# A change to a kernel

A Trainium2 kernel in Tile. Each change is traced through the code before it is run; then its result is given, and at the end why.

## The inputs

From the reference program:

~~~python
D_MODEL = 1024
BATCH = 1
SEQ = 256
DEPTH = 2
GRID_W = 64
CTX_LEN = 256
MIX_WIDTH = D_MODEL
FNET_WIDTH = MIX_WIDTH // 2
FNET_GROUPS = 4
FNET_GROUP_DIM = FNET_WIDTH // FNET_GROUPS
GLA_WIDTH = MIX_WIDTH - FNET_WIDTH
GLA_HEADS = 4
GLA_DV = GLA_WIDTH // GLA_HEADS
GLA_DK = GLA_DV // 2
GLA_QK = GLA_HEADS * GLA_DK
GATE_RANK = 16
GATE_NORMALIZER = 16.0
GLA_CHUNK = 64
D_FF = 2816
N_EXPERTS = 8
TOP_K = 2
EXPERT_FF = 3584
N_DENSE = (DEPTH + 1) // 2
N_MOE = DEPTH // 2
EPS = 1e-6
SPLIT_POINTS = (FNET_WIDTH,
                FNET_WIDTH + GLA_QK,
                FNET_WIDTH + 2 * GLA_QK,
                FNET_WIDTH + 2 * GLA_QK + GLA_WIDTH,
                FNET_WIDTH + 2 * GLA_QK + 2 * GLA_WIDTH,
                FNET_WIDTH + 2 * GLA_QK + 2 * GLA_WIDTH + GATE_RANK)
IN_WIDTH = FNET_WIDTH + 2 * GLA_QK + 2 * GLA_WIDTH + 2 * GATE_RANK
kernel_name = 'hybrid_fnet_gla_moe_dit'
_drawn_inputs = setup_inputs
def setup_inputs(seed: int = 0) -> dict:
    key = jax.random.key(seed)
    ks = jax.random.split(key, 26)
    nrm = lambda k, shape, s: jax.random.normal(k, shape, jnp.float32) * s
    D = D_MODEL
    return {
        'x': nrm(ks[0], (BATCH, SEQ, D), 1.0),
        'c': nrm(ks[1], (BATCH, D), 1.0),
        'ctx': nrm(ks[2], (BATCH, CTX_LEN, D), 1.0),
        'c_ctx': nrm(ks[3], (D,), 1.0),
        'w_mod': nrm(ks[4], (DEPTH, D, 6 * D), 0.5 * D ** -0.5),
        'b_mod': nrm(ks[5], (DEPTH, 6 * D), 0.02),
        'norm_mix_w': 1.0 + nrm(ks[6], (DEPTH, D), 0.02),
        'norm_ffn_w': 1.0 + nrm(ks[7], (DEPTH, D), 0.02),
        'w_in': nrm(ks[8], (DEPTH, D, IN_WIDTH), D ** -0.5),
        'w_gate_f': nrm(ks[9], (DEPTH, GATE_RANK, GLA_QK), GATE_RANK ** -0.5),
        'b_gate_f': nrm(ks[10], (DEPTH, GLA_QK), 0.5),
        'w_gate_b': nrm(ks[11], (DEPTH, GATE_RANK, GLA_QK), GATE_RANK ** -0.5),
        'b_gate_b': nrm(ks[12], (DEPTH, GLA_QK), 0.5),
        'gla_norm_w': 1.0 + nrm(ks[13], (DEPTH, GLA_DV), 0.02),
        'w_out': nrm(ks[14], (DEPTH, MIX_WIDTH, D), MIX_WIDTH ** -0.5),
        'ffn_w1': nrm(ks[15], (N_DENSE, D, D_FF), D ** -0.5),
        'ffn_w3': nrm(ks[16], (N_DENSE, D, D_FF), D ** -0.5),
        'ffn_w2': nrm(ks[17], (N_DENSE, D_FF, D), D_FF ** -0.5),
        'router_w': nrm(ks[18], (N_MOE, D, N_EXPERTS), D ** -0.5),
        'moe_w1': nrm(ks[19], (N_MOE, N_EXPERTS, D, EXPERT_FF), D ** -0.5),
        'moe_w3': nrm(ks[20], (N_MOE, N_EXPERTS, D, EXPERT_FF), D ** -0.5),
        'moe_w2': nrm(ks[21], (N_MOE, N_EXPERTS, EXPERT_FF, D), EXPERT_FF ** -0.5),
        'final_norm_w': 1.0 + nrm(ks[22], (D,), 0.02),
    }
def setup_inputs(seed=0):
    import zlib
    import numpy as np
    out = dict(_drawn_inputs(seed))
    spreads = {}
    factors = {'norm_mix_w': 4.62, 'norm_ffn_w': 3.311, 'gla_norm_w': 8.0, 'final_norm_w': 2.83}
    for name, (base, spread) in spreads.items():
        noise = np.random.default_rng([zlib.crc32(name.encode()), seed]).standard_normal(out[name].shape)
        drawn = base * np.exp(spread * noise) if base else spread * noise
        out[name] = __import__('jax').numpy.asarray(drawn.astype(out[name].dtype))
    for name, factor in factors.items():
        out[name] = (out[name] * factor).astype(out[name].dtype)
    return out
~~~

## The kernel

This version passes the check below. Parts that the changes do not touch are left out, as marked.

~~~python
import math
from contextlib import ExitStack
import numpy as np
import concourse.bass as bass
import concourse.tile as tile
from concourse import mybir
from concourse._compat import with_exitstack
F32 = mybir.dt.float32
F32R = mybir.dt.float32r
BF = mybir.dt.bfloat16
I32 = mybir.dt.int32
U32 = mybir.dt.uint32
AF = mybir.ActivationFunctionType
OP = mybir.AluOpType
PSUM = bass.MemoryType.PSUM
D = 1024
L = 256
KB = 8
DFF = 2816
NFB = DFF // 128
NE = 8
EFF = 3584
EPS = 1e-6
LEVELS = [1, 2, 4, 8, 16, 32, 64]
NRM, NHM, NLM, AHI, ALO = 12, 3, 2, 2, 1
LATER = 250
MA = 2
NHB = 4
TURNS = (128, 64, 128, 64, 128, 64, 128, 64)
LONG, SHORT = iter((0, 1, 2, 3)), iter((4, 5, 6, 7))
RANKS = [next(LONG) if n == 128 else next(SHORT) for n in TURNS]
CHUNKS = [(0, 1024), (1024, 1024), (2048, 1024), (3072, 512)]
U0, Q0, K0, V0, G0, L0 = 0, 512, 768, 1024, 1536, 2048
def host_consts():
    i = np.arange(128)
    ident = np.eye(128)
    tri1 = i[:, None] <= i[None, :]
    sq = np.stack([ident, np.ones((128, 128)), tri1], 1)
    masks = []
    for h in LEVELS:
        m = ((i[:, None] // (2 * h)) == (i[None, :] // (2 * h))) & ((i[:, None] // h) != (i[None, :] // h))
        masks.append(m)
    masks = np.stack(masks, 1).astype(np.int32)
    l = np.arange(L)
    ang = 2 * np.pi * ((l[:, None] * l[None, :]) % L) / L
# ... lines 46 to 60 left out
def hybrid_kernel(ctx: ExitStack, tc: tile.TileContext, a: dict, out: bass.AP, dbg=None, upto="end"):
# ... lines 62 to 66 left out
    consts = ctx.enter_context(tc.tile_pool(name="consts", bufs=1))
# ... lines 68 to 87 left out
    def place_of(x, n, keep=False):
        if x in places:
            make, again = places[x].pop(0)
            if again and not keep:
                places[x].append((make, again - 1))
# ... lines 93 to 111 left out
    def split_unit(u, place=None):
        raw, shape = u
        with tc.high_priority():
            hi, lo = place or (place_of("hi", raw.shape[1]), place_of("lo", raw.shape[1]))
            ins = nc.scalar.activation(hi, raw, AF.Copy).ins
            behind(ins, W.pop("after", None))
            if place is None:
                W["last"] = ins
            nc.vector.tensor_tensor(lo, raw, hi.bitcast(F32), op=OP.subtract)
        return [x.rearrange("p (a b) -> p a b", a=shape[0]) for x in (hi, lo)]
    def wsrc(w2d, r0, nb, c0, cols):
        return w2d[r0:r0 + nb * 128, c0:c0 + cols].rearrange("(k p) c -> p k c", p=128)
    def mm3(ps, lh, ll, rh, rl, start, stop):
        nc.tensor.matmul(ps, lh, rh, start=start, stop=False)
        nc.tensor.matmul(ps, lh, rl, start=False, stop=False)
        nc.tensor.matmul(ps, ll, rh, start=False, stop=stop)
# ... lines 128 to 132 left out
    class InOrder:
        def __init__(self, engine):
            self.engine, self.last = engine, None
        def __getattr__(self, name):
            def call(*args, **kw):
                r = getattr(self.engine, name)(*args, **kw)
                behind(r.ins, self.last)
                self.last = r.ins
                return r
            return call
    dv, av = InOrder(nc.vector), InOrder(nc.scalar)
# ... lines 144 to 150 left out
    def table_act(dst, src, func, **kw):
# ... lines 152 to 154 left out
        tables["users"].append(ins)
    def table_av(dst, src, func):
        table_for(func)
        ins = av.activation(dst, src, func).ins
        behind(ins, tables["load"])
        tables["users"].append(ins)
    cols = consts.tile([128, 56], F32, name="cols")
    nc.scalar.dma_start(cols, a["k_cols"])
# ... lines 163 to 168 left out
    ident, ones, tri1 = (sqc[:, j, :] for j in range(3))
# ... lines 170 to 178 left out
    pcol = cols[:, 16:50]
    cs = consts.tile([128, 16], F32, name="cs")
# ... lines 181 to 192 left out
    for s in range(2):
        xs = mx0.tile([128, 2, D], F32, name="xs", tag=("ul", "gs")[s])
        for t in range(2):
            xin.append(xs[:, t, :])
    def rstd_of(ss, pool, first=None):
        y = pool.tile([128, 1], F32, name="rsy", tag="rsy", bufs=4)
        v = pool.tile([128, 1], F32, name="rsv", tag="rsv", bufs=4)
        bias = epsc if first is None else first
        table_act(y, ss, AF.Ln, scale=1.0 / D, bias=bias)
        nc.vector.scalar_tensor_tensor(v, ss, 1.0 / D, bias, op0=OP.mult, op1=OP.add)
        table_act(y, y, AF.Exp, scale=-0.5)
        nc.vector.scalar_tensor_tensor(v, y, v, y, op0=OP.mult, op1=OP.mult)
        nc.vector.tensor_scalar(v, v, -0.5, 1.5, op0=OP.mult, op1=OP.add)
        nc.vector.tensor_mul(y, y, v)
        return y
    def rstd_newton(ss, first, pool, i):
        v, w, y, t = (pool.tile([128, 1], F32, name=f"rn{j}", tag=f"rn{j}{i}") for j in range(4))
        nc.vector.scalar_tensor_tensor(v, ss, 1.0 / D, first, op0=OP.mult, op1=OP.add)
        nc.vector.tensor_scalar(t.bitcast(I32), v.bitcast(I32), 1, None, op0=OP.logical_shift_right)
        nc.vector.tensor_scalar(w, v, -0.5, None, op0=OP.mult)
        nc.vector.tensor_scalar(y.bitcast(I32), t.bitcast(I32), -1.0, float(0x5F3759DF), op0=OP.mult, op1=OP.add)
        yield
        for _ in range(3):
            nc.vector.scalar_tensor_tensor(t, y, w, y, op0=OP.mult, op1=OP.mult)
            yield
            nc.vector.scalar_tensor_tensor(y, t, 1.5, y, op0=OP.add, op1=OP.mult)
            yield
        yield y
    def norm_tile(xt, pool, bufs=2, junk=None):
        ss = cA.tile([128, 1], F32, name="ss", tag="ss", bufs=4)
        xn = xt if junk is not None else pool.tile([128, D], F32, name="xn", tag="xn", bufs=bufs)
        nc.scalar.activation(xn if junk is None else junk, xt, AF.Square, accum_out=ss)
        y = rstd_of(ss, cA)
        nc.vector.tensor_scalar(xn, xt, y, None, op0=OP.mult)
        return xn
    def h_steps(xns, blks, acol, bcol, pool, tr, h32tag, off=0, mix=(0, 1)):
        for k2 in range(4):
            ps = tr([128, 512]).rearrange("p (j t) -> p j t", j=2)
            for j in range(2):
                kb = 2 * k2 + j
                for t in range(2):
                    nc.tensor.transpose(ps[:, j, t * 128:(t + 1) * 128],
                                        xns[t][:, kb * 128:(kb + 1) * 128], ident)
            for j in range(2):
# ... lines 237 to 242 left out
                if mix[kb % len(mix)]:
                    W["act"] = nc.scalar.activation(hi, ps[:, j, :], AF.Identity, scale=ak, bias=bk).ins
                    nc.vector.tensor_scalar(h32, ps[:, j, :], ak, bk, op0=OP.mult, op1=OP.add)
                else:
                    nc.scalar.activation(h32, ps[:, j, :], AF.Identity, scale=ak, bias=bk)
                    nc.scalar.activation(hi, h32, AF.Copy)
                W["dve"] = nc.vector.tensor_tensor(lo, h32, hi.bitcast(F32), op=OP.subtract).ins
            yield
    with tc.high_priority():
        table_act(cs, cols[:, 0:16], AF.Silu)
        nc.vector.tensor_copy(cst[:, :, 0:2], cs.rearrange("p (x k) -> p k x", x=2))
    nc.vector.tensor_copy(sel, ident.rearrange("p (c q) -> p c q", c=4)[:, :, 0:2])
# ... lines 255 to 264 left out
    for kb in range(KB):
# ... lines 266 to 276 left out
        if 0 < kb < 7:
            nc.tensor.matmul(idle, ident, raw[:, 0:512], start=True, stop=True)
    with tc.high_priority():
        nc.scalar.activation(rows[:, 0:256], mps[:, 0:256], AF.Copy)
# ... lines 281 to 287 left out
    def acols(l, which, mc, x):
        o = (0 if which == 0 else 16) + l * 8
        ac = modp.tile([128, 8], F32, name=f"ac{l}{which}{x}")
        nc.vector.scalar_tensor_tensor(ac, mc[:, x, 8:16], 1.0, pcol[:, o:o + 8], op0=OP.add, op1=OP.mult)
# ... lines 292 to 301 left out
    def x_steps():
# ... lines 303 to 308 left out
        yield from h_first[1]
    if "h" in dbg:
        for kb in range(KB):
# ... lines 312 to 321 left out
    def mod_chunk(l, col, n_src, rows_out=None, cols_out=None):
        accs = []
        for x in range(n_src):
            acc = spot(10 + x)
            nc.gpsimd.memset(acc, 0.0)
            nc.scalar.dma_start(acc[0:1, :], a["b_mod"][l:l + 1, col:col + 512])
            accs.append(acc)
        for q in range(4):
            raw, _ = load_unit(wsrc(a["w_mod"][l], q * 256, 2, col, 512), (2, 512), ring="mraw")
            rv = raw.rearrange("p (a b) -> p a b", a=2)
            for k in range(2):
                kb = q * 2 + k
                for x in range(n_src):
                    with later(LATER):
                        nc.vector.scalar_tensor_tensor(accs[x], rv[:, k, :], cs[:, x * 8 + kb:x * 8 + kb + 1],
                                                       accs[x], op0=OP.mult, op1=OP.add)
            yield
        for x in range(n_src):
            ps = small([128, 512])
            if rows_out is not None:
                nc.tensor.matmul(ps, ones, accs[x], start=True, stop=True)
                nc.scalar.activation(rows_out[x], ps, AF.Copy)
            else:
                for j in range(4):
                    nc.tensor.matmul(ps[:, j:j + 1], accs[x][:, j * 128:(j + 1) * 128], ones[:, 0:1],
                                     start=True, stop=True)
                nc.vector.tensor_copy(cols_out[x], ps[:, 0:4])
    gcol = modp.tile([128, 8], F32, name="gcol")
    def g_mod(l, which, n_src):
        col = (2 if which == 1 else 5) * D
        if (l, which) == (1, 2):
            for hh in range(2):
                yield from mod_chunk(l, col + hh * 512, n_src, cols_out=[gcol[:, hh * 4:(hh + 1) * 4]])
# ... lines 355 to 357 left out
        for hh in range(2):
            yield from mod_chunk(l, col + hh * 512, n_src,
                                 rows_out=[g[:, hh * 512:(hh + 1) * 512] for g in gp[l, which]])
    def s_mod(l, which, n_src):
        mc = modp.tile([128, 2, 16], F32, name="modc", tag="modc", bufs=2)
        modc[l, which] = mc
        for ch in range(4):
            yield from mod_chunk(l, (0 if which == 0 else 3) * D + ch * 512, n_src,
# ... lines 366 to 373 left out
    def gate_weights(l, his, los):
        turn["mraw"] = 2
        raw = load_unit(wsrc(a["w_in"][l], 0, 8, L0, 32), (8, 32), ring="mraw")[0].rearrange("p (k d c) -> p k d c", k=8, d=2)
        for i in range(2):
# ... lines 378 to 380 left out
            flat = gin[i].rearrange("p k g c -> p (k g c)")
            with tc.high_priority():
                nc.scalar.activation(his[i], flat, AF.Copy)
                nc.vector.tensor_tensor(los[i], flat, his[i].bitcast(F32), op=OP.subtract)
        return [[x.rearrange("p (k c) -> p k c", k=4) for x in part] for part in (his, los)]
    def mixer(l, hb, mx, mxe, psp, cat, wl, h_next, mods):
        first = l == 0
        seqs = (0, 1) if first else (1,)
        coff = 0 if first else 256
# ... lines 390 to 393 left out
        def block(name, n, dt, tag=None):
            if first or n > 2:
# ... lines 396 to 405 left out
        def feat(c0, ncol, s0, sink):
            n = 512 - s0 * 256
            nb = ncol // 128
            ps = [psp.tile([128, 512], F32, name="mm", tag="mm", bufs=4) for _ in range(nb)]
            for qd in range(2):
                hi, lo = split_unit(load_unit(wsrc(w, qd * 512, 4, c0, ncol), (4, ncol)))
                for c in range(nb):
# ... lines 413 to 419 left out
        def gates_keys(seqs=(0, 1)):
# ... lines 421 to 423 left out
            if first:
                pull(h_next, 1)
            for s in range(2):
# ... lines 427 to 435 left out
                nc.scalar.activation(lfl[:, ts], ps[0][:, ts], AF.Identity, bias=cols[:, 50:51])
                for c in range(2):
                    for i in (0, nch[s] - 1):
                        nc.scalar.activation(ch[s][:, i, c * 256:(c + 1) * 256], ps[1 + c][:, ts], AF.Copy)
        def tok(c0, tiles, sink):
# ... lines 441 to 443 left out
            for qd in range(4):
                hi, lo = split_unit(load_unit(wsrc(w, qd * 256, 2, c0, 512), (2, 512)))
# ... lines 446 to 474 left out
        def pick(s, rows, i, o, n, h, step):
            base = ch[s][rows, i, o:o + 1]
            return bass.AP(tensor=base.tensor, offset=base.offset,
                           ap=[list(base.ap[0]), [2 * h, n // (2 * h)], [step * 512 + h, 2], [1, h]])
# ... lines 479 to 485 left out
        def gla():
# ... lines 487 to 490 left out
            for i in range(4):
# ... lines 492 to 495 left out
                table_act(t1, t1, AF.Exp, scale=-1.0)
                table_act(t1, t1, AF.Ln, bias=1.0)
                nc.vector.scalar_tensor_tensor(t1, z, 0.0, t1, op0=OP.min, op1=OP.subtract)
                for s in range(2):
                    table_act(eb[s][:, dr, c * 256:(c + 1) * 256], t1[:, s * 256:(s + 1) * 256], AF.Exp,
                              scale=1.0 / 16)
# ... lines 502 to 507 left out
            for s in seqs:
# ... lines 509 to 513 left out
                for r in range(2):
                    nc.scalar.activation(A[s][r], P[r], AF.Copy, scale=2.0)
            yield
            for lv, h in enumerate(LEVELS):
                for s in range(2):
                    if s in seqs:
                        km = kms.pop() if kms else mx.tile([128, 512], F32, name="km", tag="km", bufs=2)
                        nc.scalar.activation(km, pick(s, slice(0, 128), 0, 0, 512, h, 3), AF.Copy)
# ... lines 522 to 528 left out
            def between(s):
# ... lines 530 to 532 left out
                for r in range(2):
                    nc.scalar.activation(X[s][r], P[r], AF.Copy)
            if first:
# ... lines 536 to 539 left out
            for dr in range(2):
                tp = bank()
                for c in range(2):
                    for t in range(2):
                        o = (c * 2 + t) * 128
                        nc.tensor.transpose(tp[:, o:o + 128], ch[0][:, dr * (nch[0] - 1), c * 256 + t * 128:c * 256 + (t + 1) * 128],
                                            ident)
                nc.scalar.activation(kt[dr].rearrange("p c t x -> p (c t x)"), tp, AF.Copy)
# ... lines 548 to 672 left out
        for c0 in range(2):
# ... lines 674 to 690 left out
    def w_out(l, cat, seqs, psp, resid, gx, tmp, coff, half, step=None, last=None):
# ... lines 692 to 699 left out
        def add(ps, s, t, hh):
# ... lines 701 to 735 left out
        if kb not in cats:
# ... lines 737 to 757 left out
        for kb in range(8):
# ... lines 759 to 764 left out
    rxp = tc.alloc_tile_pool(name="rx", bufs=1, side="right", reuse_waits="tile")
# ... lines 766 to 768 left out
        some = [hbp.tile([128, 2, 512], F32R, name="hbk") for _ in range(4)]
# ... lines 770 to 774 left out
    ff = tc.alloc_tile_pool(name="ff", bufs=1, side="right", reuse_waits="tile")
# ... lines 776 to 780 left out
    class Norms:
# ... lines 782 to 785 left out
        def half(self, t, hh):
# ... lines 787 to 803 left out
        def step(self):
# ... lines 805 to 817 left out
        for kb in range(8):
# ... lines 819 to 838 left out
    before = rt[:, 0:64].rearrange("p (e f) -> p e f", e=8)
# ... lines 840 to 856 left out
        for kb in range(KB):
            mm3(p[:, ts], w[0][:, kb, :], w[1][:, kb, :], h2[kb][:, 0, ts], h2[kb][:, 1, ts], kb == 0, kb == KB - 1)
    def gated(p1, p3):
        sil = ff.tile([128, 512], F32, name="sil", tag="sil", bufs=2)
# ... lines 861 to 867 left out
    for gi, (f0, nf) in enumerate(groups):
        hT = []
        first = []
        if gi == 0:
            first = [(up_weights(f, n), up_bank()) for f, n in ((0, "ffn_w1"), (0, "ffn_w3"), (1, "ffn_w1"))]
# ... lines 873 to 888 left out
        last = gi == 2
        if last:
# ... lines 891 to 896 left out
            AXM = acols(1, 1, modc[1, 1], 0)
# ... lines 898 to 903 left out
        for tiles in (((0, 1), (2, 3)) if last else ((0, 1, 2, 3),)):
# ... lines 905 to 939 left out
    ps1 = tc.alloc_tile_pool(name="ps1", bufs=1, space=PSUM, reuse_waits="tile")
# ... lines 941 to 943 left out
    def cat1(kb):
        if kb not in cats1:
            pair = hbp.tile([128, 2, 2, 256], F32R, name="hbk")
            k0 = kb - kb % 2
            cats1.update({k0: pair[:, 0], k0 + 1: pair[:, 1]})
# ... lines 949 to 952 left out
    mixer(1, h1, mx1, mxe, ps1, cat1, wl1, n1.gens.pop(), iter(()))
# ... lines 954 to 957 left out
    def logits(t, hh):
        if hh == 0:
            lgp[t] = small(None)[:, :NE]
        ps = small(None)
        for j in range(4):
            c0 = hh * 512 + j * 128
            nc.tensor.transpose(ps[:, j * 128:(j + 1) * 128], resid[t][:, c0:c0 + 128], ident)
        xT = mx1e()
        nc.scalar.activation(xT, ps, AF.Copy)
# ... lines 967 to 970 left out
        if hh:
            VEC[0].scalar_tensor_tensor(lg[:, t - 2, :], lgp[t], nM.ys[t], lgb, op0=OP.mult, op1=OP.add)
# ... lines 973 to 976 left out
    oh0 = rxp.tile([128, 2, 128], F32, name="oh", tag="oh0")
    g0 = []
    def one_hot(oh, e, t):
        return VEC[0].tensor_scalar(oh[:, t], iota, pm[:, t, e:e + 1], nM.ys[2 + t],
                                op0=OP.is_equal, op1=OP.mult)
    def route(t):
# ... lines 983 to 990 left out
        dv.tensor_reduce(rank[:, t], c1, axis=mybir.AxisListType.X, op=OP.add)
# ... lines 992 to 998 left out
    def gather_first(t):
        if t == 0:
            g0.extend(ps1.tile([128, 512], F32, name="g0", tag="mm", bufs=4) for _ in range(2))
        for kb in range(KB):
# ... lines 1003 to 1005 left out
    def router_half(t, hh):
        nM.half(t, hh)
        routing.append(logits(t, hh))
# ... lines 1009 to 1016 left out
    def moe_up(wn, i, c0, cols, k0, nk):
        return load_unit(wsrc(expert(wn, i), k0 * 128, nk, c0, cols), (nk, cols))
# ... lines 1019 to 1023 left out
    held = dict(places)
    places.clear()
    def split_ahead(qd):
        i, part = qd // 2, slice(qd % 2 * 1024, (qd % 2 + 1) * 1024)
        W["after"] = W["last"]
# ... lines 1029 to 1068 left out
    mo = tc.alloc_tile_pool(name="moe", bufs=1, side="right", reuse_waits="tile")
    mb = tc.alloc_tile_pool(name="moeb", bufs=1, side="right", reuse_waits="tile")
    wm = ctx.enter_context(tc.tile_pool(name="weightsM", bufs=1, reuse_waits="tile"))
# ... lines 1072 to 1075 left out
    HG = {0: tokens(0)}
# ... lines 1077 to 1087 left out
    hgh, hgl = HG[0]
    h32 = [mb.tile([128, 4, 128], F32, name="h32", tag="ys", bufs=2) for _ in range(2)]
    for turn_ in range(2):
        for eng in range(2):
            for j in range(4):
# ... lines 1093 to 1095 left out
                if eng:
                    dv.tensor_scalar(h32[k4][:, j, :], pj, ak, bk, op0=OP.mult, op1=OP.add)
                else:
                    W["after"] = av.activation(hgh[:, kb, :], pj, AF.Identity, scale=ak, bias=bk).ins
# ... lines 1100 to 1103 left out
    dv.tensor_reduce(den, comb, axis=mybir.AxisListType.X, op=OP.add)
# ... lines 1105 to 1107 left out
    psM = ctx.enter_context(tc.tile_pool(name="psM", bufs=1, space=PSUM, reuse_waits="tile"))
# ... lines 1109 to 1111 left out
    def scps():
        return psM.tile([128, 512], F32, name="sc", tag="sc", bufs=6 - NHB)
    acc = []
    turns = modp.tile([128, 6, 8], F32, name="turns")
    def plan():
        nc.tensor.matmul(cntp, ones, selm, start=True, stop=True)
        yield
        sc = [mo.tile([128, 6, 8, 8], F32, name="plan", tag="sil", bufs=2) for _ in range(2)]
        by, c1, c2 = sc[0], sc[1][:, 0], sc[1][:, 1]
# ... lines 1121 to 1134 left out
        dv.tensor_reduce(rk, c1, axis=mybir.AxisListType.X, op=OP.add)
# ... lines 1136 to 1140 left out
        dv.tensor_reduce(turns, by, axis=mybir.AxisListType.X, op=OP.add)
        yield
        dv.tensor_copy(whole[:, 0:8], turns[:, 4])
        dv.tensor_tensor(key, turns[:, 5], rooms, op=OP.subtract)
        dv.tensor_reduce(rk[:, 0:1], key, axis=mybir.AxisListType.X, op=OP.max)
        dv.tensor_reduce(rk[:, 1:2], src[:, 5], axis=mybir.AxisListType.X, op=OP.max)
        dv.tensor_scalar(rk[:, 0:1], rk[:, 0:1], 0.0, None, op0=OP.max)
        dv.tensor_copy(whole[:, 8:10], rk[:, 0:2])
    gates = []
    fws = []
    def expert_pass(base, rooms_of, number, PM, CB):
        OH = {0: oh0}
        behind_work = []
        short = lambda e: rooms_of[e] == 64
        def gather(e):
            if e or PM is not by_turn:
                OH[e] = (mo if e % 2 else rxp).tile([128, 2, 128], F32, name="oh", tag=f"oh{e % 2}")
            oh, n = OH[e], rooms_of[e]
            for t in range(2):
                for o in range(0, 128, n):
                    dv.tensor_scalar(oh[:, t, o:o + n], iota[:, 0:n], PM(t, e), nM.ys[2 + t],
                                     op0=OP.is_equal, op1=OP.mult)
            yield
            if short(e):
                HG[e] = hg = mb.tile([128, KB, 64], F32, name="hgs", tag=f"hg{e % 2}")
                ps = scps()
                for k4 in range(2):
                    for kb in range(4 * k4, 4 * k4 + 4):
                        for t in range(2):
                            nc.tensor.matmul(ps[:, kb * 64:(kb + 1) * 64], resid[2 + t][:, kb * 128:(kb + 1) * 128],
                                             oh[:, t, 0:64], start=(t == 0), stop=(t == 1))
                    yield
                for kb in range(KB):
                    av.activation(hg[:, kb, :], ps[:, kb * 64:(kb + 1) * 64], AF.Identity,
                                  scale=AXM[0][:, kb:kb + 1], bias=AXM[1][:, kb:kb + 1])
                return
            HG[e] = tokens(e)
            for k4 in range(2):
                ps = scps()
                for j in range(4):
                    kb = 4 * k4 + j
                    for t in range(2):
                        nc.tensor.matmul(ps[:, j * 128:(j + 1) * 128], resid[2 + t][:, kb * 128:(kb + 1) * 128],
                                         oh[:, t, :], start=(t == 0), stop=(t == 1))
                yield
                h32 = mb.tile([128, 4, 128], F32, name="h32", tag="ys", bufs=2)
                hgh, hgl = (x[:, 4 * k4:4 * k4 + 4, :] for x in HG[e])
                for j in range(4):
                    kb = 4 * k4 + j
                    av.activation(h32[:, j, :], ps[:, j * 128:(j + 1) * 128], AF.Identity,
                                  scale=AXM[0][:, kb:kb + 1], bias=AXM[1][:, kb:kb + 1])
                av.activation(hgh, h32, AF.Copy)
                yield
                dv.tensor_tensor(hgl, h32, hgh.bitcast(F32), op=OP.subtract)
        def add_rows(e, hh, t, ps):
            if not acc:
                acc.append(mb.tile([128, 2, D], F32, name="macc", tag="macc"))
            to = acc[0][:, t, hh * 512:(hh + 1) * 512]
            if e == 0 and base == 0:
                dv.tensor_scalar(to, ps, CB(t, e), None, op0=OP.mult)
            else:
                dv.scalar_tensor_tensor(to, ps, CB(t, e), to, op0=OP.mult, op1=OP.add)
            if e == NE - 1:
                squared(t, hh)
        def finish(e, y):
            oh = OH[e]
            gated = base > 0 or e == NE - 1
            ps = scps()
            for t in range(2):
                nc.tensor.transpose(ps[:, t * 128:(t + 1) * 128], oh[:, t, :], ident)
            def high(hh):
                yh, yl = (mb.tile([128, 512], F32R, name=n, tag="ys", bufs=2) for n in ("yh", "yl"))
                av.activation(yh, y[hh], AF.Copy)
                return yh, yl
            if not gated and not short(e):
                yh, yl = high(0)
                yield
            oht = mo.tile([128, 256], F32 if gated or short(e) else F32R, name="oht", tag="oht")
            dv.tensor_scalar(oht, ps[:, 0:256], 0.0, None, op0=OP.is_gt)
            o = [oht[:, t * 128:(t + 1) * 128] for t in range(2)]
            if short(e):
                ys = mb.tile([128, 512], F32, name="yg", tag="ys", bufs=2)
                for hh in range(2):
# ... lines 1224 to 1226 left out
                    elif hh == 0:
                        av.activation(ys, y[0], AF.Copy)
                yield
                for t in range(2):
                    ps = [scps() for _ in range(2)]
# ... lines 1232 to 1239 left out
            if gated:
                yield
                for hh in range(2):
# ... lines 1243 to 1245 left out
                    ps = [scps() for _ in range(2)]
# ... lines 1247 to 1252 left out
            for hh in range(2):
# ... lines 1254 to 1261 left out
                ps = [scps() for _ in range(2)]
# ... lines 1263 to 1271 left out
        def gate_rows():
            if gates:
                return
            gates.append(place_of("raw", D, keep=True))
            for hh in range(2):
                dg = mb.tile([128, 4, 128], F32, name="dg", tag="ys", bufs=2)
                for j in range(4):
                    k = 4 * hh + j
                    dv.tensor_scalar(dg[:, j, :], ident, gcol[:, k:k + 1], None, op0=OP.mult)
                yield
                ps = scps()
                nc.tensor.matmul(ps, ones, dg.rearrange("p a b -> p (a b)"), start=True, stop=True)
                yield
                av.activation(gates[0][:, hh * 512:(hh + 1) * 512], ps, AF.Copy)
                yield
        def residual():
            for t in range(2):
                for cc in (slice(0, 512), slice(512, 1024)):
                    dv.tensor_mul(acc[0][:, t, cc], acc[0][:, t, cc], gates[0][:, cc])
                    yield
                    dv.tensor_add(acc[0][:, t, cc], acc[0][:, t, cc], resid[2 + t][:, cc])
                    yield
        H, Y, HT, chunks = {}, {}, {}, []
        if base or PM is not by_turn:
            dv.last = av.last = None
        def gate(e, c):
            HT[e, c] = sil = mo.tile([128, 2, 512], F32, name="sil", tag="sil", bufs=2)
            n = min(512, CHUNKS[c][1] // (2 if short(e) else 1))
            for b, h in enumerate(H[0]):
                table_av(sil[:, b, :n], h[:, :n], AF.Silu)
        def chunk(e, c):
            sil, cols = HT[e, c], CHUNKS[c][1]
            step = cols // 256
            n = min(512, cols // (2 if short(e) else 1))
            for b, h in enumerate(H[1]):
                dv.tensor_mul(sil[:, b, :n], sil[:, b, :n], h[:, :n])
            if c == 2:
                behind_work.append(gather(e + 1) if e + 1 < NE else residual() if base == 0 else iter(()))
            if e == NE - 1 and c == 1 and base == 0:
                behind_work.append(gate_rows())
            if e == 0 and c == 0 and PM is by_turn:
                behind_work.append(plan())
            yield
            flat = sil.rearrange("p b c -> p (b c)")
            if short(e):
                ps = scps()
                for j in range(step):
                    nc.tensor.transpose(ps[:, j * 128:(j + 1) * 128], flat[:, j:cols // 2:step], ident)
                yield
                ht = mo.tile([128, 4, 2, 64], F32, name="hts", tag="ht", bufs=2)
                av.activation(ht[:, :step].rearrange("p j h s -> p (j h s)"), ps[:, :step * 128], AF.Copy)
                HT[e, c] = ht
                return
            ht = mo.tile([128, 2, 8, 128], F32R, name="ht", tag="ht", bufs=2)
            for b in range(cols // 512):
                ps = scps()
                for f in range(4):
                    i = 4 * b + f
                    o = i // step * (cols // 2) + i % step
                    nc.tensor.transpose(ps[:, f * 128:(f + 1) * 128], flat[:, o:o + 127 * step + 1:step], ident)
                yield
                ps4 = ps.rearrange("p (f s) -> p f s", f=4)
                hi, lo = (ht[:, x, 4 * b:4 * b + 4] for x in range(2))
                av.activation(hi, ps4, AF.Copy)
                dv.tensor_tensor(lo, ps4, hi.bitcast(F32), op=OP.subtract)
            HT[e, c] = ht
        def up(e, c, i, k0, nk, then):
            c0, cols = CHUNKS[c]
            def products(hi, lo):
                nb = 1 if short(e) else cols // 512
                if k0 == 0:
                    H[i] = [psM.tile([128, 512], F32, name="h", tag="h", bufs=NHB) for _ in range(nb)]
                if short(e):
                    n = cols // 2
                    for j in range(nk):
                        for x in range(2):
                            nc.tensor.matmul(H[i][0][x * 64:x * 64 + 64, :n], HG[e][:, k0 + j, :],
                                             hi[:, j, x * n:(x + 1) * n], start=(k0 + j == 0), stop=(k0 + j == 7))
                    return then
                hgh, hgl = HG[e]
                for b in range(nb):
                    bc = slice(b * 512, (b + 1) * 512)
                    for j in range(nk):
                        kb = k0 + j
                        nc.tensor.matmul(H[i][b], hgh[:, kb, :], hi[:, j, bc], start=(kb == 0), stop=False)
                        nc.tensor.matmul(H[i][b], hgh[:, kb, :], lo[:, j, bc], start=False, stop=False)
                    for j in range(nk):
                        kb = k0 + j
                        nc.tensor.matmul(H[i][b], hgl[:, kb, :], hi[:, j, bc], start=False, stop=(kb == 7))
                return then
            return (lambda: moe_up(("moe_w1", "moe_w3")[i], number(e), c0, cols, k0, nk)), products, short(e)
        def down(e, c, half, j0, nj, then):
            c0, cols = CHUNKS[c]
            step = cols // 256
            first, last = c == 0 and half == 0 and j0 == 0, c == len(CHUNKS) - 1 and half == 1 and j0 + nj == step
            def products(hi, lo):
                if first:
                    Y[e] = [psM.tile([128, 512], F32, name="y", tag="y", bufs=2) for _ in range(1 if short(e) else 2)]
                ht = HT[e, c]
                for j in range(nj):
                    on, off = first and j == 0, last and j == nj - 1
                    for hh in range(2):
                        xc = slice(hh * 512, (hh + 1) * 512)
                        if short(e):
                            nc.tensor.matmul(Y[e][0][hh * 64:hh * 64 + 64], ht[:, j0 + j, half], hi[:, j, xc],
                                             start=on, stop=off)
                        else:
                            f = half * step + j0 + j
                            mm3(Y[e][hh], ht[:, 0, f, :], ht[:, 1, f, :], hi[:, j, xc], lo[:, j, xc], on, off)
                return then
            def load():
                r0 = c0 + half * (cols // 2)
                rows = expert("moe_w2", number(e))[r0:r0 + cols // 2].rearrange("(p s) d -> p s d", s=step)
                return load_unit(rows[:, j0:j0 + nj], (nj, D))
            return load, products, short(e)
        def downs(e, c, nj, then):
            step = CHUNKS[c][1] // 256
            for half in range(2):
                for j0 in range(0, step, nj):
                    yield down(e, c, half, j0, nj, then if half and j0 + nj == step else None)
        def steps():
            end = len(CHUNKS) - 1
            for e in range(NE):
                for c, (c0, cols) in enumerate(CHUNKS):
                    small_ = e == NE - 1 and c == end
                    nk = (1024 if small_ else 2048) // cols
                    for i in range(2):
                        for k0 in range(0, KB, nk):
                            then = (lambda e=e, c=c: chunks.append(chunk(e, c))) if i else lambda e=e, c=c: gate(e, c)
                            yield up(e, c, i, k0, nk, then if k0 + nk == KB else None)
                    if e or c:
                        prev = (e, c - 1) if c else (e - 1, end)
                        yield from downs(*prev, 1 if small_ else 2, None if c else
                                         lambda p=e - 1: behind_work.append(finish(p, Y[p])))
            def finished():
                for _ in finish(NE - 1, Y[NE - 1]):
                    pass
            yield from downs(NE - 1, end, 1, finished)
        if base:
            dv.tensor_scalar(pm, pm, -float(base), None, op0=OP.add)
        if PM is not by_turn:
            for _ in gather(0):
                pass
        todo, his, ahead, todo_done = steps(), [], [], []
        def fill():
            while len(his) + len(ahead) < AHI:
                load, products, whole_ = next(todo, (None, None, None))
                if load is None:
                    if not todo_done:
                        todo_done.append(1)
                        fws.append(place_of("raw", D))
# ... lines 1423 to 1427 left out
                if isinstance(u, tuple):
                    raw, shape = u
                    hi = None
                    if not whole_:
                        hi = place_of("hi", raw.shape[1])
                        with tc.high_priority():
                            behind(av.activation(hi, raw, AF.Copy).ins, W.pop("after", None))
                    u = raw, shape, hi
                his.append((u, products))
            while his and len(ahead) < ALO:
# ... lines 1438 to 1447 left out
                ahead.append((u, products))
        fill()
        while ahead:
# ... lines 1451 to 1453 left out
            while behind_work and not pull(behind_work[0], 1):
                behind_work.pop(0)
# ... lines 1456 to 1461 left out
    def squared(t, hh):
# ... lines 1463 to 1467 left out
        if hh == 0:
            nc.vector.tensor_scalar(ss, ss, 1.0 / D, EPS, op0=OP.mult, op1=OP.add)
            nc.gpsimd.tensor_mul(r[:, cc], acc[0][:, t, cc], fws[-1][:, cc])
    def output():
        gens = [rstd_newton(ssf[:, t, 1:2], ssf[:, t, 0:1], modp, t) for t in range(2)]
        yf = list(zip(*gens))[-1]
        for hh in range(2):
            cc = slice(hh * 512, (hh + 1) * 512)
            for t in range(2):
                if hh:
                    nc.vector.scalar_tensor_tensor(res[t][:, cc], acc[0][:, t, cc], yf[t], fws[-1][:, cc],
                                                   op0=OP.mult, op1=OP.mult)
                else:
                    nc.scalar.activation(res[t][:, cc], res[t][:, cc], AF.Copy, scale=yf[t])
# ... lines 1482 to 1484 left out
    def number(e):
        if e not in kept:
            kept[e] = nc.values_load(whole[0:1, e:e + 1], engines=[SP], min_val=0, max_val=NE - 1,
# ... lines 1488 to 1496 left out
    if upto != "nofb":
        for column, room, base in ((8, 0, 0), (9, 128, 128)):
            over = nc.values_load(whole[0:1, column:column + 1], min_val=0, max_val=256)
            with tc.If(over > room):
                tables.update(load=None, users=[])
                expert_pass(base, (128,) * NE, lambda e: e, by_number, lambda t, e: comb[:, t, e:e + 1])
# ... lines 1503 to 1505 left out
    mo.release()
# ... lines 1507 to 1510 left out
def kernel(**inputs):
    import concourse.bacc as bacc
    from concourse.bass_utils import run_bass_kernel_spmd
# ... lines 1514 to 1516 left out
    cols = np.concatenate([np.reshape(inputs[n], (-1, 128)) for n in
                           ("c", "c_ctx", "norm_mix_w", "norm_ffn_w", "gla_norm_w")] + [np.zeros((6, 128), np.float32)])
    cols[50, 16::32] = 1
    arrays["k_cols"] = np.ascontiguousarray(cols.T)
    gw = np.zeros((4, 32, 2, 128), np.float32)
    for g in range(4):
        d, half = "fb"[g // 2], slice(g % 2 * 128, g % 2 * 128 + 128)
        gw[g, :16] = np.swapaxes(inputs["w_gate_" + d][:, :, half], 0, 1)
        gw[g, 16] = inputs["b_gate_" + d][:, half]
# ... lines 1526 to 1533 left out
~~~

## The check

Each version is built for the chip and then run in the instruction-level simulator with its race detector on. The run must end, and the outputs must be finite and agree with the reference within bounds. A version can fail by a data race, a semaphore race, a deadlock, NaN or inf, wrong values, a read of memory that it has not written, or a refusal by the build. The simulator fills memory that was never written with NaN and refuses most reads of bytes that still belong to an earlier tile. Tile gives a tile its slot at its first write; tiles of one tag take their slots in the order in which the code first writes them, while other ready work may be reordered; a deadlock over slots is found when the kernel is built.

## Change 1, to the kernel above

~~~diff
--- before.py
+++ after.py
@@ -30,6 +30,8 @@
 LONG, SHORT = iter((0, 1, 2, 3)), iter((4, 5, 6, 7))
 RANKS = [next(LONG) if n == 128 else next(SHORT) for n in TURNS]
 CHUNKS = [(0, 1024), (1024, 1024), (2048, 1024), (3072, 512)]
+WIDE = [(0, 2048), (2048, 1536)]
+WIDE_END = [(0, 2048), (2048, 1024), (3072, 512)]
 U0, Q0, K0, V0, G0, L0 = 0, 512, 768, 1024, 1536, 2048
 def host_consts():
     i = np.arange(128)
@@ -1152,6 +1154,8 @@
         OH = {0: oh0}
         behind_work = []
         short = lambda e: rooms_of[e] == 64
+        def chunks_of(e):
+            return CHUNKS if not short(e) else WIDE_END if e == NE - 1 else WIDE
         def gather(e):
             if e or PM is not by_turn:
                 OH[e] = (mo if e % 2 else rxp).tile([128, 2, 128], F32, name="oh", tag=f"oh{e % 2}")
@@ -1294,32 +1298,36 @@
         H, Y, HT, chunks = {}, {}, {}, []
         if base or PM is not by_turn:
             dv.last = av.last = None
+        def part_of(e, c, b):
+            return min(512, chunks_of(e)[c][1] // (2 if short(e) else 1) - 512 * b)
         def gate(e, c):
             HT[e, c] = sil = mo.tile([128, 2, 512], F32, name="sil", tag="sil", bufs=2)
-            n = min(512, CHUNKS[c][1] // (2 if short(e) else 1))
             for b, h in enumerate(H[0]):
+                n = part_of(e, c, b)
                 table_av(sil[:, b, :n], h[:, :n], AF.Silu)
         def chunk(e, c):
-            sil, cols = HT[e, c], CHUNKS[c][1]
+            sil, cols = HT[e, c], chunks_of(e)[c][1]
             step = cols // 256
-            n = min(512, cols // (2 if short(e) else 1))
             for b, h in enumerate(H[1]):
+                n = part_of(e, c, b)
                 dv.tensor_mul(sil[:, b, :n], sil[:, b, :n], h[:, :n])
-            if c == 2:
-                behind_work.append(gather(e + 1) if e + 1 < NE else residual() if base == 0 else iter(()))
+            if c == len(chunks_of(e)) - 2 and e + 1 < NE:
+                behind_work.append(gather(e + 1))
             if e == NE - 1 and c == 1 and base == 0:
-                behind_work.append(gate_rows())
+                behind_work.extend([gate_rows(), residual()])
             if e == 0 and c == 0 and PM is by_turn:
                 behind_work.append(plan())
             yield
             flat = sil.rearrange("p b c -> p (b c)")
             if short(e):
-                ps = scps()
-                for j in range(step):
-                    nc.tensor.transpose(ps[:, j * 128:(j + 1) * 128], flat[:, j:cols // 2:step], ident)
-                yield
-                ht = mo.tile([128, 4, 2, 64], F32, name="hts", tag="ht", bufs=2)
-                av.activation(ht[:, :step].rearrange("p j h s -> p (j h s)"), ps[:, :step * 128], AF.Copy)
+                ht = mo.tile([128, 8, 2, 64], F32, name="hts", tag="ht", bufs=2)
+                for j0 in range(0, step, 4):
+                    ps = scps()
+                    n = min(4, step - j0)
+                    for j in range(n):
+                        nc.tensor.transpose(ps[:, j * 128:(j + 1) * 128], flat[:, j0 + j:cols // 2:step], ident)
+                    yield
+                    av.activation(ht[:, j0:j0 + n].rearrange("p j h s -> p (j h s)"), ps[:, :n * 128], AF.Copy)
                 HT[e, c] = ht
                 return
             ht = mo.tile([128, 2, 8, 128], F32R, name="ht", tag="ht", bufs=2)
@@ -1336,17 +1344,19 @@
                 dv.tensor_tensor(lo, ps4, hi.bitcast(F32), op=OP.subtract)
             HT[e, c] = ht
         def up(e, c, i, k0, nk, then):
-            c0, cols = CHUNKS[c]
+            c0, cols = chunks_of(e)[c]
             def products(hi, lo):
-                nb = 1 if short(e) else cols // 512
+                nb = -(-cols // (1024 if short(e) else 512))
                 if k0 == 0:
                     H[i] = [psM.tile([128, 512], F32, name="h", tag="h", bufs=NHB) for _ in range(nb)]
                 if short(e):
-                    n = cols // 2
                     for j in range(nk):
-                        for x in range(2):
-                            nc.tensor.matmul(H[i][0][x * 64:x * 64 + 64, :n], HG[e][:, k0 + j, :],
-                                             hi[:, j, x * n:(x + 1) * n], start=(k0 + j == 0), stop=(k0 + j == 7))
+                        for b in range(nb):
+                            n = part_of(e, c, b)
+                            for x in range(2):
+                                o = x * cols // 2 + 512 * b
+                                nc.tensor.matmul(H[i][b][x * 64:x * 64 + 64, :n], HG[e][:, k0 + j, :], hi[:, j, o:o + n],
+                                                 start=(k0 + j == 0), stop=(k0 + j == 7))
                     return then
                 hgh, hgl = HG[e]
                 for b in range(nb):
@@ -1361,9 +1371,9 @@
                 return then
             return (lambda: moe_up(("moe_w1", "moe_w3")[i], number(e), c0, cols, k0, nk)), products, short(e)
         def down(e, c, half, j0, nj, then):
-            c0, cols = CHUNKS[c]
+            c0, cols = chunks_of(e)[c]
             step = cols // 256
-            first, last = c == 0 and half == 0 and j0 == 0, c == len(CHUNKS) - 1 and half == 1 and j0 + nj == step
+            first, last = c == 0 and half == 0 and j0 == 0, c == len(chunks_of(e)) - 1 and half == 1 and j0 + nj == step
             def products(hi, lo):
                 if first:
                     Y[e] = [psM.tile([128, 512], F32, name="y", tag="y", bufs=2) for _ in range(1 if short(e) else 2)]
@@ -1385,28 +1395,28 @@
                 return load_unit(rows[:, j0:j0 + nj], (nj, D))
             return load, products, short(e)
         def downs(e, c, nj, then):
-            step = CHUNKS[c][1] // 256
+            step = chunks_of(e)[c][1] // 256
             for half in range(2):
                 for j0 in range(0, step, nj):
                     yield down(e, c, half, j0, nj, then if half and j0 + nj == step else None)
         def steps():
-            end = len(CHUNKS) - 1
+            end = [len(chunks_of(e)) - 1 for e in range(NE)]
             for e in range(NE):
-                for c, (c0, cols) in enumerate(CHUNKS):
-                    small_ = e == NE - 1 and c == end
+                for c, (c0, cols) in enumerate(chunks_of(e)):
+                    small_ = e == NE - 1 and c == end[e]
                     nk = (1024 if small_ else 2048) // cols
                     for i in range(2):
                         for k0 in range(0, KB, nk):
                             then = (lambda e=e, c=c: chunks.append(chunk(e, c))) if i else lambda e=e, c=c: gate(e, c)
                             yield up(e, c, i, k0, nk, then if k0 + nk == KB else None)
                     if e or c:
-                        prev = (e, c - 1) if c else (e - 1, end)
+                        prev = (e, c - 1) if c else (e - 1, end[e - 1])
                         yield from downs(*prev, 1 if small_ else 2, None if c else
                                          lambda p=e - 1: behind_work.append(finish(p, Y[p])))
             def finished():
                 for _ in finish(NE - 1, Y[NE - 1]):
                     pass
-            yield from downs(NE - 1, end, 1, finished)
+            yield from downs(NE - 1, end[NE - 1], 1, finished)
         if base:
             dv.tensor_scalar(pm, pm, -float(base), None, op0=OP.add)
         if PM is not by_turn:
~~~

### Trace

1. Hunks in order.
   - Lists: WIDE and WIDE_END added.
   - `chunks_of(e)`: short experts use WIDE, expert 7 WIDE_END, long ones CHUNKS.
   - `part_of`: columns of bank b.
   - `gate` and `chunk`: tags "sil", "h", "sc", "ht". The gather trigger moves from `c == 2` to `c == len(chunks_of(e)) - 2`, and residual now follows `gate_rows()`.
   - Short transposes: groups of four into "sc", and "hts" grows to [128, 8, 2, 64].
   - `up`: short experts use up to two "h" banks.
   - `down`, `downs`, `steps`: chunk counts per expert.

2. Do the column ranges fit in `up`? For cols = 2048, nb = 2 and n = 512, 512; o = 0, 512 for x = 0 and 1024, 1536 for x = 1. For cols = 1536, nb = 2 and n = 512, 256; o = 0, 512 and 768, 1280, ending at 1536. For expert 7 with 1024, nb = 1 and n = 512; with 512, n = 256. Each product stays within one 2 KiB bank. `nk` is 1, 1 for WIDE, so a unit holds 2048 or 1536 columns, no more than before. Every range is covered exactly once.

3. Do the start flags clear a neighbour? Each H[i][b] is its own tile, hence its own bank. The two x halves write partitions 0-63 and 64-127, which are different quadrants, and the Trainium skill's page on PSUM says that `first_mm` clears bits per bank and written quadrant. Each bank and quadrant carries one group over k0 = 0..7. The "h" tag needs 2 + 2 of NHB = 4, and the next H[0] takes the banks that `gate` has already read. No harm there.

4. Do the transposes read written columns? For 1536, sil[:, 0, :512] and sil[:, 1, :256] make flat 0..767 contiguous. Step is 6; j0 = 0 does four and j0 = 4 does two. The last slice starts at 5 and ends at 5 + 127*6 = 767. For 2048, 7 + 127*8 = 1023. Row p, j is c0 + half*(cols/2) + p*step + j, which is the load's `"(p s) d -> p s d"`. `ht` takes 4096 bytes under a tag whose long tile takes 8192. This closes.

5. Do `downs` and the long arithmetic agree? Steps 8, 6, 4 with nj = 2 end exactly (6+2, 4+2, 2+2), and step 2 with nj = 1 does too. `last` uses the expert's own length. For long experts `part_of` gives 512 and 512, or 512 for the last chunk. Values agree.

6. Does the second "sc" tile of a short chunk collide with `finish`? chunk(3,0) now emits products, transposes, copy plus transposes, copy, with three yields. The long chunk has the same three yields, and the fallback pass with base = 0 and rooms of 128 already builds it beside a non-gated `finish` two units later. The pattern of held banks is the one that pass has, so this addition brings no new hold.

7. Does the moved gather meet a tile still wanted? The slots: `oh0` is a tile of rxp with tag "oh0", and rxp has bufs=1. `OH[e] = (mo if e % 2 else rxp).tile(..., tag=f"oh{e % 2}")` gives OH[2] that very slot. OH[0] is last read in `finish(0, Y[0])`, by `nc.tensor.transpose(ps[:, t * 128:(t + 1) * 128], oh[:, t, :], ident)`.
   - Before the change, gather(2) was appended by chunk(1, 2), long after finish(0).
   - Now chunks_of(1) is WIDE, length 2, and the trigger is c == 0: the first pull of chunk(1, 0) appends gather(2).

8. When is finish(0) appended? In `steps` for e = 1, c = 0: eight up units for i = 0, eight for i = 1, then downs(0, 3). That chunk has cols 512, step 2, nj 2, so two units. Call the last up unit T; its `then` appends chunk(1, 0). The down units are T+1 and T+2, and the `then` of T+2 appends finish(0). The lines that pull `chunks` (among 1451-1461) are left out; with one pull per unit, the first pull of chunk(1, 0) falls at T or T+1, ahead of T+2.

9. Can behind_work reorder them? The printed lines are `while behind_work and not pull(behind_work[0], 1): behind_work.pop(0)`, a queue served from the front. gather(2) stands at the front and must end before finish(0) emits anything. Its first pull emits `dv.tensor_scalar(oh[:, t, o:o + n], ...)`, the first write of OH[2]. Later pulls emit `ps = scps()` with matmuls reading OH[2].

10. Does the slot ever come free? OH[2]'s first write needs OH[0] released, and a release depends on all accessors of the tile, among them finish(0)'s transposes. Those write a "sc" tile that the code writes after gather(2)'s two "sc" tiles. Tiles of one tag are first written in code order, so finish(0)'s tile waits for gather(2)'s, whose matmuls wait for OH[2]. The ring is: OH[2] write, OH[0] release, finish(0) transpose, "sc" order, gather(2) matmul, OH[2] write.

11. Is there an escape through another buffer? "oh0" has one slot, and gather(2) passes `if e or PM is not by_turn` since e = 2. High priority cannot help, because the edges are slot and data edges. The same shape returns at e = 3 (gather(4) against OH[2], finish(2)) and at e = 5. The long experts keep c = 2 as trigger and are unaffected: gather(3) there follows finish(1).

12. The tail: for expert 7, c = 1 appends `gate_rows()` then `residual()`, so gates[0] is written before residual reads it. Additions of expert 7 to acc come in finish(7), after residual's products of acc in code; the old code also put residual at c == 2, and the scaled rows go through the gated branch. No new fault shows.

13. Weighing: arithmetic, banks and shapes hold. The moved gather asks for the single "oh0" slot before the code has emitted the last reader of its occupant, and the "sc" order closes the ring. The forecast is a slot deadlock found while the kernel is built, resting only on the chunk being pulled within two units.

Verdict before the run: it deadlocks (chance of passing: 17 in 100).

### Result

The version deadlocked.

~~~text
DeadlockException: Deadlock detected!
Tile oh_7617 (needed by I-7618, InstTensorScalarPtr from kernel.py::140) is waiting for a slot of tag 'oh0' of pool 'rx' (bufs=1); all of that tag's slots are held by oh_6271.
Tile y_7815 (needed by I-7816, InstMatmult from kernel.py::1386) is waiting for a slot of tag 'y' (without tag= or offset=, a tile's tag is its name) of pool 'psM' (bufs=2); all of that tag's slots are held by y_6976, y_6977.
Tile raw_7934 (needed by I-7935, InstDMACopy from kernel.py::104) is waiting for a slot of tag 'raw8' of pool 'weightsM' (bufs=1); all of that tag's slots are held by raw_7805.
If the tiles on a line above must be live at the same time, raise bufs= for their tag or give some of them another tag.
  line 1540, in kernel: with tile.TileContext(nc) as tc:
~~~

## Trying a fix

Steps 7 to 10 found it: `oh_7617` is OH[2], waiting for `oh0`, held by `oh_6271`, OH[0]. Y[0]'s `y_6976, y_6977` likewise await finish(0). The repair tried here queues gather(e + 1) after finish(e - 1): at c == 1 for WIDE, still c == 2 for CHUNKS.

~~~diff
--- before.py
+++ after.py
@@ -1312,5 +1312,5 @@
                 n = part_of(e, c, b)
                 dv.tensor_mul(sil[:, b, :n], sil[:, b, :n], h[:, :n])
-            if c == len(chunks_of(e)) - 2 and e + 1 < NE:
+            if c == max(1, len(chunks_of(e)) - 2) and e + 1 < NE:
                 behind_work.append(gather(e + 1))
             if e == NE - 1 and c == 1 and base == 0:
~~~

For experts 1, 3 and 5, finish(e - 1) is queued before the sixteen up units of chunk 1, so OH[e - 1] and its Y tiles are released first. The later gather needs about six pulls, and downs(e, 0) gives eight units before up(e + 1, 0) reads HG. The remaining risks are finish(0) beside the now longer short chunk over two "sc" slots, and the left-out rotation of "raw" places. Chance of passing: 77 in 100.

The patched version passed the check.

The run confirms that the build finishes and the outputs agree once gather(e + 1) is queued in chunk 1 of the WIDE experts; it was not run on a chip. The patch removes the fault and keeps the wide chunks; the gather is now queued only at the end of chunk 1's up units. The eight units set against about six pulls assume one pull per unit, which rests on left-out lines.

## Why change 1 failed

The deciding rule is Tile's slot rule, which the description of the check states: a tile gets its slot at its first write, and tiles of one tag are first written in code order. A tag with one slot therefore needs every reader of its holder to be able to run before the next tile's first write. Before the change, four chunks for each expert protected these lines: `finish` was queued during c = 0 and the gather at `if c == 2`.

On a chip. The build stops while the instructions are being ordered, so no program exists and nothing reaches a chip.

The trace in hindsight. The forecast was right. Step 7 decided it by finding that the trigger for expert 1 is now c == 0, and step 8 placed finish(0) two down units after the last up unit.

Step 8 rested on left-out lines for one pull per unit; the deadlock agrees with the order it gives but does not count the pulls. Step 10's "sc" edge is an inference that the message does not print. Step 11's repeats at e = 3 and e = 5 follow from the code; the patched version moves all three triggers together, so its run does not test them apart. Steps 6 and 12 leaned partly on left-out parts of `finish`, and the patched version, which keeps those lines, passed with them.

To carry over. When a change shortens a loop whose trip number triggers the allocation of the next tile under a one-slot tag, check that the last reader of the present holder is still emitted before that tile's first write, or, if it is emitted later, that nothing makes it wait for the new tile. Here the order of the "sc" tiles makes it wait. Follow the order in which both enter the work queue.
